# A change to a kernel

A Trainium2 kernel in Tile for eight cores. Each change is traced through the code before it is run; then its result is given, and at the end why.

## The inputs

From the reference program:

~~~python
D_MODEL = 1024
BATCH = 1
SEQ = 1024
DEPTH = 1
D_MIX = D_MODEL
CONV_CH = D_MIX // 2
CONV_GROUPS = 8
N_HEADS = 8
HEAD_DIM = 64
ATT_CH = N_HEADS * HEAD_DIM
CONV_WIDTH = 31
GRID_W = 64
MAX_KH = 8
KW = 16
EPS = 1e-6
PROJ_OUT = 3 * CONV_CH + 4 * ATT_CH
kernel_name = "hybrid_conformer_conv_natten_block"
_first_inputs = setup_float32
_narrow_inputs = setup_float32
_drawn_inputs = setup_float32
def setup_float32(seed: int = 0) -> dict:
    key = jax.random.key(0)
    ks = jax.random.split(key, 16)
    f32 = jnp.float32
    nrm = lambda k, s: jax.random.normal(k, s, f32)
    return {
        "x": nrm(ks[0], (BATCH, SEQ, D_MODEL)),
        "ln_g": 1.0 + 0.01 * nrm(ks[1], (DEPTH, D_MODEL)),
        "w_in": nrm(ks[2], (DEPTH, D_MODEL, PROJ_OUT)) * D_MODEL ** -0.5,
        "b_in": 0.01 * nrm(ks[3], (DEPTH, PROJ_OUT)),
        "dw_w": nrm(ks[4], (DEPTH, CONV_WIDTH, CONV_CH)) * CONV_WIDTH ** -0.5,
        "dw_b": 0.01 * nrm(ks[5], (DEPTH, CONV_CH)),
        "cln_g": 1.0 + 0.01 * nrm(ks[6], (DEPTH, CONV_CH)),
        "cln_b": 0.01 * nrm(ks[7], (DEPTH, CONV_CH)),
        "pw_w": nrm(ks[8], (DEPTH, CONV_CH, CONV_CH)) * CONV_CH ** -0.5,
        "pw_b": 0.01 * nrm(ks[9], (DEPTH, CONV_CH)),
        "rpb": 0.02 * nrm(ks[10], (DEPTH, N_HEADS, 2 * MAX_KH - 1, 2 * KW - 1)),
        "gn_conv_g": 1.0 + 0.01 * nrm(ks[11], (DEPTH, CONV_CH)),
        "gn_att_g": 1.0 + 0.01 * nrm(ks[12], (DEPTH, ATT_CH)),
        "w_out": nrm(ks[13], (DEPTH, D_MIX, D_MODEL)) * D_MIX ** -0.5,
        "final_g": 1.0 + 0.01 * nrm(ks[14], (D_MODEL,)),
    }
def setup_float32(seed=0):
    import zlib
    import numpy as np
    out = dict(_first_inputs(seed))
    spreads = {}
    factors = {'ln_g': 5.827,
     'dw_b': 29.293,
     'cln_g': 62.635,
     'cln_b': 64.0,
     'pw_b': 45.797,
     'rpb': 8.0,
     'gn_conv_g': 62.548,
     'gn_att_g': 64.0,
     'final_g': 33.043,
     'b_in': 6.355}
    for name, (base, spread) in spreads.items():
        noise = np.random.default_rng([zlib.crc32(name.encode()), seed]).standard_normal(out[name].shape)
        drawn = base * np.exp(spread * noise) if base else spread * noise
        out[name] = __import__('jax').numpy.asarray(drawn.astype(out[name].dtype))
    for name, factor in factors.items():
        out[name] = (out[name] * factor).astype(out[name].dtype)
    return out
def setup_float32(seed=0):
    out = dict(_narrow_inputs(seed))
    wider = {'cln_g': 8.97,
     'cln_b': 9.09,
     'pw_b': 8.93,
     'gn_conv_g': 8.89,
     'gn_att_g': 9.11,
     'final_g': 6.47}
    for name, times in wider.items():
        mean = out[name].mean()
        out[name] = (mean + times * (out[name] - mean)).astype(out[name].dtype)
    return out
def setup_float32(seed=0):
    import zlib
    import numpy as np
    out = dict(_drawn_inputs(seed))
    spreads = {}
    factors = {}
    for name, (base, spread) in spreads.items():
        noise = np.random.default_rng([zlib.crc32(name.encode()), seed]).standard_normal(out[name].shape)
        drawn = base * np.exp(spread * noise) if base else spread * noise
        out[name] = __import__('jax').numpy.asarray(drawn.astype(out[name].dtype))
    for name, factor in factors.items():
        out[name] = (out[name] * factor).astype(out[name].dtype)
    return out
def setup_inputs():
    return {k: jnp.asarray(v).astype(jnp.bfloat16) for k, v in setup_float32(0).items()}
~~~

## The kernel

This version passes the check below. Lines that stand in the diff are not repeated here, as marked.

~~~python
from concourse import mybir, bass
from concourse.replica_groups import logical_to_physical_core_id, get_dma_mask_from_physical
AF = mybir.ActivationFunctionType
ALU = mybir.AluOpType
BF = mybir.dt.bfloat16
F32 = mybir.dt.float32
EPS = 1e-6
EIGHT = ("core_a", "core_b", "hbm")
MASK = 30000.0
def input_shard_spec():
    return {
        "x": (None, EIGHT, None),
        "dw_w": (None, None, EIGHT),
        "dw_b": (None, EIGHT),
        "gn_att_g": (None, EIGHT),
        "gn_conv_g": (None, EIGHT),
        "rpb": (None, EIGHT, None, None),
    }
def kernel(tc, ins, outs):
    nc = tc.nc
    out = outs[0]
    with tc.sbuf_pool(name="sbuf", bufs=1) as sb, tc.psum_pool(name="ps", bufs=8) as pp:
        _body(tc, nc, ins, out, sb, pp)
def _body(tc, nc, ins, out, sb, pp):
    V, S, G, T = nc.vector, nc.scalar, nc.gpsimd, nc.tensor
    cnt = [0]
    def psf():
        cnt[0] += 1
        return pp.tile([128, 512], F32, name=f"ps{cnt[0]}", tag="ps")
    def psb():
        cnt[0] += 1
        return pp.tile([128, 1024], BF, name=f"ps{cnt[0]}", tag="ps")
    def st(shape, dt, name):
        return sb.tile(shape, dt, name=name)
    def ts(out, in0, s1, s2, op0, op1=None, eng=V):
        if op1 is None:
            eng.tensor_scalar(out=out, in0=in0, scalar1=s1, scalar2=None, op0=op0)
        else:
            eng.tensor_scalar(out=out, in0=in0, scalar1=s1, scalar2=s2, op0=op0, op1=op1)
    def tt(out, in0, in1, op, eng=V):
        eng.tensor_tensor(out=out, in0=in0, in1=in1, op=op)
    hn = [st([128, 2, 8, 128], BF, f"hn{i}") for i in range(4)]
    hm = [st([128, 2, 128], BF, f"hm{i}") for i in range(4)]
    uR = st([128, 4, 128], BF, "uR")
    zR = st([128, 4, 128], BF, "zR")
    yA = [st([128, 4, 64], BF, f"yA{w}") for w in range(2)]
# ... lines 47 to 94 stand in the diff
        ones512 = st([128, 128], BF, "ones512")
        V.memset(ones512[:], 1.0 / 512)
        rm = st([128, 12], BF, "rm")
        V.memset(rm[:], MASK)
        for p in range(4):
# ... lines 100 to 105 stand in the diff
        ssb = st([128, 1], F32, "ssb")
        ss = st([128, 1], F32, "ss")
        rstd = st([128, 1], F32, "rstd")
        S.activation(junk[:], xs[:, 512:1024], AF.Square, accum_out=ssa[:])
        V.tensor_tensor_reduce(out=junk2[:], in0=xs[:, 0:512], in1=xs[:, 0:512], scale=1.0, scalar=0.0, op0=ALU.mult, op1=ALU.add, accum_out=ssb[:])
# ... lines 111 to 156 stand in the diff
        pps = psb()
# ... lines 158 to 178 stand in the diff
        V.tensor_copy(dt_[:], di[:])
        cm = [st([128, 48], BF, f"cm{w}") for w in range(2)]
        for w in range(2):
            o1 = (ALU.is_lt, -8.5) if w == 0 else (ALU.is_gt, 7.5)
            o2 = (ALU.is_gt, 7.5) if w == 0 else (ALU.is_lt, -8.5)
            esl = slice(24, 48) if w == 0 else slice(0, 24)
            tmp = st([128, 24], BF, f"cmt{w}")
            ts(cm[w][:], dt_[:], o1[1], MASK, o1[0], ALU.mult)
            ts(tmp[:], dt_[:, esl], o2[1], MASK, o2[0], ALU.mult)
            tt(cm[w][:, esl], cm[w][:, esl], tmp[:], ALU.add)
        NK = [384, 512, 512, 384]
        OFF = [0, 384, 896, 1408]
        D0 = [4, 0, 0, 0]
        DN = [8, 12, 12, 8]
# ... lines 193 to 199 stand in the diff
        V.tensor_copy(pair[:, 0:64], id2[:])
        V.tensor_copy(pair[:, 64:128], id2[:])
        bd = st([128, 8, 16], BF, "bd")
# ... lines 203 to 216 stand in the diff
            be = 40 if w == 0 else 0
            for j in range(4):
                src = gr if j in (1, 2) else gt
                n = DN[j]
                d = slice(D0[j], D0[j] + n)
                nA = n * 32
                tt(tb[w][:, OFF[j]:OFF[j] + nA].rearrange("p (r c) -> p r c", c=32), src[:, d, 8:40],
                   cm[w][:, 8:40].unsqueeze(1).to_broadcast([128, n, 32]), ALU.add)
# ... lines 225 to 320 stand in the diff
            S.activation(rr[:], lr[:], AF.Exp, scale=-0.5)
            oz = st([64, 512], BF, f"oz{w}")
            tt(oz[:].rearrange("p (r c) -> p r c", c=32), a[0:64, :].rearrange("p (r c) -> p r c", c=32),
               zs[0:64, :].rearrange("p (r c) -> p r c", c=64)[:, :, 32 * w:32 * w + 32], ALU.mult)
            yT = st([64, 512], BF, f"yT{w}")
            tt(yT[:], oz[:], rr[:], ALU.mult)
# ... lines 327 to 379 stand in the diff
            ct[name] = st([128, 4, 128], dt, name)
            return ct[name]
        def bc4(ap):
            return ap.unsqueeze(1).to_broadcast([128, 4, 128])
        def ct1():
            mu = psf()
            for j in range(4):
                T.matmul(mu[:, 0:128], ones512[:], uR[:, j, :], start=(j == 0), stop=(j == 3))
            tt(t4("cent")[:], uR[:], bc4(mu[:, 0:128]), ALU.subtract)
            tt(t4("cent2")[:], ct["cent"][:], ct["cent"][:], ALU.mult)
        def ct2():
            vr = psf()
            for j in range(4):
# ... lines 393 to 422 stand in the diff
            lg = st([128, 128], F32, "lg")
            S.activation(lg[:], gs[:, 0:128], AF.Ln, bias=eps[:])
            rg = st([128, 128], BF, "rg")
            S.activation(rg[:], lg[:], AF.Exp, scale=-0.5)
            rgv = rg[:].rearrange("p (r w c) -> p w r c", r=2, w=2)
            for w in range(2):
# ... lines 429 to 446 stand in the diff
            fp = psf()
            T.matmul(fp[:, 0:1], pair[:], fs[:], start=True, stop=True)
            fr = st([128, 1], F32, f"fr{w}")
# ... lines 450 to 507 stand in the diff
~~~

## The check

Each version is built for the chip and then run in the instruction-level simulator with its race detector on. The run must end, and the outputs must be finite and agree with the reference within bounds. A version can fail by a data race, a semaphore race, a deadlock, NaN or inf, wrong values, a read of memory that it has not written, or a refusal by the build. The simulator fills memory that was never written with NaN and refuses most reads of bytes that still belong to an earlier tile. Tile gives a tile its slot at its first write; tiles of one tag take their slots in the order in which the code first writes them, while other ready work may be reordered; a deadlock over slots is found when the kernel is built.

## Change 1, to the kernel above

~~~diff
--- before.py
+++ after.py
@@ -47,48 +47,51 @@
     ev = [st([128, 8, 512], BF, f"ev{w}") for w in range(2)]
     mine = [st([128, 512], BF, f"mine{w}") for w in range(2)]
     with tc.manual_schedule(), tc.collective(replica_groups=[list(range(8))],
-                                             shared_outs=[t[:] for t in hn + [uR, zR] + yA + ev], sems=10) as cc:
+                                             shared_outs=[t[:] for t in hn + [uR, zR] + yA + ev], sems=12) as cc:
         xs = st([128, 1024], BF, "xs")
         nc.sync.dma_start(out=xs[:, 0:512], in_=ins["x"][0, :, 0:512])
         nc.scalar.dma_start(out=xs[:, 512:1024], in_=ins["x"][0, :, 512:1024])
+        S.preload_act_table_set("natural_log_exp_and_others")
         rp = st([15, 31], BF, "rp")
-        NROW = 44
+        NROW = 48
         prow = st([NROW, 128], BF, "prow")
         lrow = st([8, 128], BF, "lrow")
         V.memset(prow[:], 0.0)
-        nc.scalar.dma_start(out=lrow[:], in_=ins["ln_g"][0].rearrange("(k p) -> k p", p=128))
-        nc.scalar.dma_start(out=rp[:], in_=ins["rpb"][0, 0])
-        nc.scalar.dma_start(out=prow[11:42, 0:64], in_=ins["dw_w"][0])
-        S.preload_act_table_set("natural_log_exp_and_others")
+        nc.sync.dma_start(out=rp[:], in_=ins["rpb"][0, 0])
+        nc.sync.dma_start(out=lrow[:], in_=ins["ln_g"][0].rearrange("(k p) -> k p", p=128))
         pid = nc.sync.partition_id()
         csl = bass.ds(pid * 64, 64)
         wv = ins["w_in"][0].rearrange("(k p) (b c) -> p k b c", p=128, b=7)
         wqkv = st([128, 8, 192], BF, "wqkv")
         wab = st([128, 8, 128], BF, "wab")
         wz = st([128, 8, 128], BF, "wz")
-        for b in range(3):
-            nc.sync.dma_start(out=wqkv[:, :, 64 * b:64 * b + 64], in_=wv[:, :, 3 + b, csl])
-        nc.sync.dma_start(out=prow[0:7, 0:64], in_=ins["b_in"][0].rearrange("(b c) -> b c", b=7)[:, csl])
-        for b in range(2):
-            nc.sync.dma_start(out=wab[:, :, 64 * b:64 * b + 64], in_=wv[:, :, b, csl])
-        for i, nm in enumerate(("dw_b", "gn_att_g", "gn_conv_g")):
-            nc.sync.dma_start(out=prow[7 + i:8 + i, 0:64], in_=ins[nm][0:1])
+        pid2 = nc.scalar.partition_id()
+        csl2 = bass.ds(pid2 * 64, 64)
+        E = nc.dram_tensor("rpb_pad", [16, 80], BF)
+        rpp = st([16, 80], BF, "rpp")
+        V.memset(rpp[:], MASK)
+        nc.sync.dma_start(out=wab[:, :, 64:128], in_=wv[:, :, 1, csl])
+        warm = st([128, 512], BF, "warm")
+        V.memset(warm[:], 0.0)
+        def heat(n):
+            wp = psf()
+            for _ in range(n):
+                T.matmul(wp[:], warm[:, 0:128], warm[:], start=True, stop=True)
+        heat(7)
         ident = st([128, 128], BF, "ident")
         G.memset(ident[:], 1.0)
         G.affine_select(out=ident[:], in_=ident[:], pattern=[[-1, 128]], compare_op=ALU.is_equal, fill=0.0, base=0, channel_multiplier=1)
         flip = st([128, 4, 32], BF, "flip")
         G.memset(flip[:], 1.0)
-        G.affine_select(out=flip[:], in_=flip[:], pattern=[[-32, 4], [1, 32]], compare_op=ALU.is_equal, fill=0.0, base=-31, channel_multiplier=1)
+        G.affine_select(out=flip[:], in_=flip[:], pattern=[[32, 4], [1, 32]], compare_op=ALU.is_equal, fill=0.0, base=-127, channel_multiplier=1)
         di = st([128, 48], mybir.dt.int32, "di")
         for p in range(4):
             G.iota(di[32 * p:32 * p + 32, :], pattern=[[1, 48]], base=-8, channel_multiplier=-1)
         eps = st([128, 1], F32, "eps")
         V.memset(eps[:], EPS)
-        rpp = st([15, 80], BF, "rpp")
-        V.memset(rpp[:], MASK)
         u2 = st([128, 528], BF, "u2")
         V.memset(u2[:, 0:8], 0.0)
-        V.memset(u2[:, 519:528], 0.0)
+        V.memset(u2[:, 520:528], 0.0)
         m2 = st([128, 128], BF, "m2")
         V.memset(m2[0:64, :], 1.0 / 64)
         V.memset(m2[64:128, :], EPS / 64)
@@ -100,6 +103,14 @@
             V.memset(rm[32 * p:32 * p + 32, p:p + 8], 0.0)
         vp = st([128, 10, 128], BF, "vp")
         V.memset(vp[:, :, 64:128], 1.0)
+        ts(rpp[0:15, 24:55], rp[:], -1.0, None, ALU.mult)
+        nc.sync.dma_start(out=E[:, :], in_=rpp[:])
+        nc.sync.dma_start(out=wab[:, :, 0:64], in_=wv[:, :, 0, csl])
+        nc.sync.dma_start(out=prow[0:7, 0:64], in_=ins["b_in"][0].rearrange("(b c) -> b c", b=7)[:, csl])
+        nc.sync.dma_start(out=prow[12:43, 0:64], in_=ins["dw_w"][0])
+        nc.sync.dma_start(out=wqkv[:, :, 128:192], in_=wv[:, :, 5, csl])
+        for i, nm in enumerate(("dw_b", "gn_att_g", "gn_conv_g")):
+            nc.sync.dma_start(out=prow[7 + i:8 + i, 0:64], in_=ins[nm][0:1])
         junk = st([128, 512], F32, "junk")
         junk2 = st([128, 512], BF, "junk2")
         ssa = st([128, 1], F32, "ssa")
@@ -111,46 +122,51 @@
         lps = psb()
         T.transpose(lps[:, 0:8], lrow[:], ident[0:8, 0:8])
         lng = st([128, 8], F32, "lng")
-        V.tensor_copy(lng[:], lps[:, 0:8])
         tt(ss[:], ssa[:], ssb[:], ALU.add)
         S.activation(rstd[:], ss[:], AF.Ln, bias=eps[:], scale=1.0 / 1024)
         S.activation(rstd[:], rstd[:], AF.Exp, scale=-0.5)
+        gf0 = st([128, 960], BF, "gf0")
+        nc.scalar.dma_start(out=gf0[:], in_=bass.AP(E[:, :].tensor, 0, [[80, 4], [1, 32], [1, 960]]))
         dhi = st([128, 128], BF, "dhi")
         dlo = st([128, 128], BF, "dlo")
         ts(dhi[:], ident[:], rstd[:], None, ALU.mult)
         V.scalar_tensor_tensor(out=dlo[:], in0=ident[:], scalar=rstd[:], in1=dhi[:], op0=ALU.mult, op1=ALU.subtract)
+        V.tensor_copy(lng[:], lps[:, 0:8])
         for half in range(2):
             ps = psf()
             for kk in range(4):
                 k = half * 4 + kk
                 for n_, d_ in enumerate((dhi, dlo)):
                     T.matmul(ps[:, 128 * kk:128 * kk + 128], xs[:, 128 * k:128 * k + 128], d_[:], start=(n_ == 0), stop=(n_ == 1))
+            if half == 1:
+                heat(4)
             for i in range(2):
                 pi = half * 2 + i
                 tt(hm[pi][:], ps[:, 256 * i:256 * i + 256].rearrange("p (k t) -> p k t", k=2),
                    lng[:, 2 * pi:2 * pi + 2].unsqueeze(2).to_broadcast([128, 2, 128]), ALU.mult)
                 inc = cc.remote_dma_broadcast_einops(hn[pi][:], hm[pi][:], remote_sem=cc.sems[pi], repeat="R p k t -> S p k R t")
                 cc.wait_inc(cc.sems[pi], inc, acquire=[hn[pi][:]])
-        nc.sync.dma_start(out=wz[:, :, 0:64], in_=wv[:, :, 6, csl])
-        nc.sync.dma_start(out=wz[:, :, 64:128], in_=wv[:, :, 2, csl])
-        E = nc.dram_tensor("rpb_pad", [15, 80], BF)
-        ts(rpp[:, 24:55], rp[:], -1.0, None, ALU.mult)
-        nc.sync.dma_start(out=E[:, :], in_=rpp[:])
-        gf0 = st([128, 12, 48], BF, "gf0")
-        for p in range(4):
-            src = bass.AP(E[:, :].tensor, (3 - p) * 80, [[1, 32], [80, 12], [1, 48]])
-            nc.sync.dma_start(out=gf0[32 * p:32 * p + 32], in_=src)
+        gate = st([1, 2], BF, "gate")
+        S.copy(gate[:], hm[3][0:1, 0, 0:2])
+        for b in range(2):
+            nc.scalar.dma_start(out=wqkv[:, :, 64 * b:64 * b + 64], in_=wv[:, :, 3 + b, csl2])
+        nc.scalar.dma_start(out=wz[:, :, 0:64], in_=wv[:, :, 6, csl2])
+        nc.scalar.dma_start(out=wz[:, :, 64:128], in_=wv[:, :, 2, csl2])
         pw = st([128, 4, 512], BF, "pw")
-        nc.sync.dma_start(out=pw[:], in_=ins["pw_w"][0].rearrange("(p j) n -> p j n", j=4))
+        nc.scalar.dma_start(out=pw[:], in_=ins["pw_w"][0].rearrange("(p j) n -> p j n", j=4))
         cgb = st([128, 12], BF, "cgb")
-        for i, nm in enumerate(("cln_g", "cln_b", "pw_b")):
-            nc.sync.dma_start(out=cgb[:, 4 * i:4 * i + 4], in_=ins[nm][0].rearrange("(p j) -> p j", j=4))
+        for i, nm in enumerate(("cln_g", "cln_b")):
+            nc.scalar.dma_start(out=cgb[:, 4 * i:4 * i + 4], in_=ins[nm][0].rearrange("(p j) -> p j", j=4))
+        pbr = st([1, 512], BF, "pbr")
+        nc.scalar.dma_start(out=pbr[:], in_=ins["pw_b"][0:1])
+        ones1 = st([1, 128], BF, "ones1")
+        G.memset(ones1[:], 1.0)
         wo = [st([128, 4, 1024], BF, f"wo{i}") for i in range(2)]
         for i in range(2):
-            nc.sync.dma_start(out=wo[i][:], in_=ins["w_out"][0, 512 * i:512 * i + 512].rearrange("(p j) n -> p j n", j=4))
+            nc.scalar.dma_start(out=wo[i][:], in_=ins["w_out"][0, 512 * i:512 * i + 512].rearrange("(p j) n -> p j n", j=4))
         gf = st([128, 512], BF, "gf")
         for h in range(2):
-            nc.sync.dma_start(out=gf[64 * h:64 * h + 64, :], in_=ins["final_g"][512 * h:512 * h + 512].partition_broadcast(64))
+            nc.scalar.dma_start(out=gf[64 * h:64 * h + 64, :], in_=ins["final_g"][512 * h:512 * h + 512].partition_broadcast(64))
         id2 = st([128, 64], BF, "id2")
         tt(id2[:], ident[:, 0:64], ident[:, 64:128], ALU.add)
         V.tensor_copy(prow[:, 64:128], prow[:, 0:64])
@@ -158,21 +174,20 @@
         T.transpose(pps[:, 0:NROW], prow[:], ident[0:NROW, 0:NROW])
         pc = st([128, NROW], F32, "pc")
         V.tensor_copy(pc[:], pps[:, 0:NROW])
-        wq = st([128, 16, 2], BF, "wq")
+        wq = st([128, 17, 2], BF, "wq")
         for s in range(2):
             sl = slice(64 * s, 64 * s + 64)
-            src = pc[sl, 10 + s:42 + s].rearrange("p (m o) -> p m o", o=2)
             for o in range(2):
-                V.tensor_copy(wq[sl, :, o], src[:, :, 1 - o])
-        cw = st([128, 32, 64], BF, "cw")
-        tt(cw[:], id2[:].unsqueeze(1).to_broadcast([128, 32, 64]),
-           wq[:].rearrange("p m o -> p (m o)").unsqueeze(2).to_broadcast([128, 32, 64]), ALU.mult, eng=G)
+                c0 = 12 - o - s
+                ts(wq[sl, :, o], pc[sl, c0:c0 + 34].rearrange("p (m o) -> p m o", o=2)[:, :, 0], 0.5, None, ALU.mult)
+        cw = st([128, 34, 64], BF, "cw")
+        tt(cw[:], id2[:].unsqueeze(1).to_broadcast([128, 34, 64]),
+           wq[:].rearrange("p m o -> p (m o)").unsqueeze(2).to_broadcast([128, 34, 64]), ALU.mult, eng=G)
         bz = st([128, 3], F32, "bz")
         for (o, col, gcol) in ((0, 6, 8), (64, 2, 9)):
             sl = slice(o, o + 64)
             V.tensor_copy(bz[sl, 0:1], pc[sl, col:col + 1])
-            ts(bz[sl, 1:2], pc[sl, gcol:gcol + 1], 0.5, None, ALU.mult)
-            ts(bz[sl, 2:3], pc[sl, col:col + 1], 0.5, None, ALU.mult)
+            V.tensor_copy(bz[sl, 1:2], pc[sl, gcol:gcol + 1])
         hbb = st([128, 1], F32, "hbb")
         ts(hbb[:], pc[:, 1:2], 0.5, None, ALU.mult)
         dt_ = st([128, 48], F32, "dt_")
@@ -193,7 +208,10 @@
         BP = [0, 0, 4, 8]
         tb = [st([128, 1792], BF, f"tb{w}") for w in range(2)]
         for w in range(2):
-            V.memset(tb[w][:], MASK)
+            for j in range(4):
+                b0 = OFF[j] + DN[j] * 32
+                lo, hi = (0, BP[j]) if BP[j] else (DN[j], 16)
+                V.memset(tb[w][:, b0 + 8 * lo:b0 + 8 * hi], MASK)
         idp = st([128, 128], BF, "idp")
         V.tensor_copy(idp[:].rearrange("p (w r c) -> p r w c", w=2, c=32), ident[:].rearrange("p (r w c) -> p r w c", w=2, c=32))
         pair = st([128, 128], F32, "pair")
@@ -203,14 +221,12 @@
         V.memset(bd[:], 1.0 / 64)
         G.affine_select(out=bd[:], in_=bd[:], pattern=[[-16, 8], [0, 16]], compare_op=ALU.is_ge, fill=0.0, base=0, channel_multiplier=1)
         G.affine_select(out=bd[:], in_=bd[:], pattern=[[16, 8], [0, 16]], compare_op=ALU.is_ge, fill=0.0, base=15, channel_multiplier=-1)
-        for w in range(2):
-            V.memset(ev[w][:], 0.0)
         gt = st([128, 12, 48], BF, "gt")
         gr = st([128, 12, 48], BF, "gr")
         def table_flip():
             for i in range(2):
                 gps = psf()
-                T.matmul(gps[:, 0:288], flip[:].rearrange("p a b -> p (a b)"), gf0[:, 6 * i:6 * i + 6].rearrange("p d e -> p (d e)"), start=True, stop=True)
+                T.matmul(gps[:, 0:288], flip[:].rearrange("p a b -> p (a b)"), gf0[:].rearrange("p (d e) -> p d e", e=80)[:, 6 * i:6 * i + 6, 0:48], start=True, stop=True)
                 S.copy(gt[:, 6 * i:6 * i + 6].rearrange("p d e -> p (d e)"), gps[:, 0:288])
             tt(gr[:], gt[:], rm[:].unsqueeze(2).to_broadcast([128, 12, 48]), ALU.add)
         def table(w):
@@ -225,96 +241,131 @@
                 bo = OFF[j] + nA + 8 * BP[j]
                 tt(tb[w][:, bo:bo + 8 * n].rearrange("p (r c) -> p r c", c=8), src[:, d, be:be + 8],
                    cm[w][:, be:be + 8].unsqueeze(1).to_broadcast([128, n, 8]), ALU.add)
-        pqk = [psf(), psf()]
+        table_flip()
+        heat(4)
+        table(0)
+        table(1)
         pv = psf()
         pab = [psf(), psf()]
         pwp = st([128, 4, 4, 128], BF, "pwp")
+        H = [slice(0, 512), slice(512, 1024)]
         def hk(k):
             return hn[k // 2][:, k % 2].rearrange("p r t -> p (r t)")
-        def proj(p, wt, k, n=512):
+        for k in range(8):
+            ho = hk(k).rearrange("p (n o) -> p o n", o=2)
+            for b in (1, 0):
+                for s_ in range(2):
+                    T.matmul(pab[b][64 * s_:64 * s_ + 64, :], wab[:, k, 64 * b:64 * b + 64], ho[:, 1 - s_], start=(k == 0), stop=(k == 7))
             for hf in range(2):
-                o = p[hf][:] if isinstance(p, list) else p[64 * hf:64 * hf + 64, :]
-                T.matmul(o, wt[:, k, :] if n == 128 else wt, hk(k)[:, 512 * hf:512 * hf + 512], start=(k == 0), stop=(k == 7))
-        for i in range(4):
-            ks = (2 * i, 2 * i + 1)
-            if i == 2:
-                table_flip()
-            for k in ks:
-                proj(pqk, wqkv[:, k, 0:128], k)
-            for k in ks:
-                proj(pv, wqkv[:, k, 128:192], k)
-            for k in ks:
-                proj(pab, wab[:, k, :], k)
-        table(0)
-        table(1)
+                T.matmul(pv[64 * hf:64 * hf + 64, :], wqkv[:, k, 128:192], hk(k)[:, H[hf]], start=(k == 0), stop=(k == 7))
+        th = st([128, 512], BF, "th")
+        S.preload_act_table_set("exp_and_others")
+        S.activation(th[:], pab[1][:], AF.Tanh, bias=hbb[:], scale=0.5)
+        S.preload_act_table_set("natural_log_exp_and_others")
+        ts(th[:], th[:], 1.0, None, ALU.add)
+        V.scalar_tensor_tensor(out=u2[:, 8:520], in0=pab[0][:], scalar=pc[:, 0:1], in1=th[:], op0=ALU.add, op1=ALU.mult)
         qT = st([64, 1024], BF, "qT")
         kT = st([64, 1024], BF, "kT")
         vs = st([128, 512], BF, "vs")
-        th = st([64, 1024], BF, "th")
-        ah = st([64, 1024], BF, "ah")
-        H = [slice(0, 512), slice(512, 1024)]
-        for hf in range(2):
+        vb = st([128, 2, 8, 8], BF, "vb")
+        def qk(hf):
+            p = psf()
+            for k in range(8):
+                T.matmul(p[:], wqkv[:, k, 0:128], hk(k)[:, H[hf]], start=(k == 0), stop=(k == 7))
+            return p
+        def qk_evac(hf, p):
+            S.activation(kT[:, H[hf]], p[64:128, :], AF.Identity, bias=pc[64:128, 4:5])
             ts(qT[:].rearrange("p (w r c) -> p r w c", w=2, c=32)[:, 8 * hf:8 * hf + 8],
-               pqk[hf][0:64, :].rearrange("p (r w c) -> p r w c", w=2, c=32), pc[0:64, 3:4], -0.125, ALU.add, ALU.mult)
-            S.activation(kT[:, H[hf]], pqk[hf][64:128, :], AF.Identity, bias=pc[64:128, 4:5])
-        ts(vs[:].rearrange("p (w r c) -> p r w c", w=2, c=32), pv[:].rearrange("p (r w c) -> p r w c", w=2, c=32),
-           pc[:, 5:6], None, ALU.add)
-        vb = st([128, 2, 8, 8], BF, "vb")
-        vsv = vs[:].rearrange("p (w r c) -> p w r c", w=2, c=32)
-        V.tensor_copy(vb[:, 0], vsv[:, 1, :, 0:8])
-        V.tensor_copy(vb[:, 1], vsv[:, 0, :, 24:32])
-        S.preload_act_table_set("exp_and_others")
-        for hf in range(2):
-            S.activation(th[:, H[hf]], pab[hf][64:128, :], AF.Tanh, bias=hbb[64:128, :], scale=0.5)
-            ts(ah[:, H[hf]], pab[hf][0:64, :], pc[0:64, 0:1], 0.5, ALU.add, ALU.mult)
-        ts(th[:], th[:], 1.0, None, ALU.add)
-        thv = th[:].rearrange("p (n o) -> p n o", o=2)
-        ahv = ah[:].rearrange("p (n o) -> p n o", o=2)
-        tt(u2[0:64, 8:520], thv[:, :, 1], ahv[:, :, 1], ALU.mult)
-        tt(u2[64:128, 7:519], thv[:, :, 0], ahv[:, :, 0], ALU.mult)
+               p[0:64, :].rearrange("p (r w c) -> p r w c", w=2, c=32), pc[0:64, 3:4], -0.125, ALU.add, ALU.mult)
+        def v_evac():
+            ts(vs[:].rearrange("p (w r c) -> p r w c", w=2, c=32), pv[:].rearrange("p (r w c) -> p r w c", w=2, c=32),
+               pc[:, 5:6], None, ALU.add)
+            vsv = vs[:].rearrange("p (w r c) -> p w r c", w=2, c=32)
+            V.tensor_copy(vb[:, 0], vsv[:, 1, :, 0:8])
+            V.tensor_copy(vb[:, 1], vsv[:, 0, :, 24:32])
+        pvt = [None]
+        def v_transpose():
+            pvt[0] = psb()
+            for w in range(2):
+                for rb in range(2):
+                    i = 2 * w + rb
+                    T.transpose(pvt[0][:, 128 * i:128 * i + 128], vs[:, 256 * w + 128 * rb:256 * w + 128 * rb + 128], ident[:])
+            for w in range(2):
+                for hf in range(2):
+                    T.transpose(pvt[0][64 * hf:64 * hf + 64, 512 + 64 * w:576 + 64 * w], vb[64 * hf:64 * hf + 64, w].rearrange("p r c -> p (r c)"),
+                                ident[64 * hf:64 * hf + 64, 64 * hf:64 * hf + 64])
+        def vp_evac():
+            for w in range(2):
+                S.copy(vp[:, 5 * w:5 * w + 4, 0:64].rearrange("p (h r) c -> p r h c", h=2),
+                       pvt[0][:, 256 * w:256 * w + 256].rearrange("p (r h c) -> p r h c", r=2, h=2))
+            V.tensor_copy(vp[:].rearrange("p (w k) c -> p w k c", w=2)[:, :, 4, 0:64], pvt[0][:, 512:640].rearrange("p (w c) -> p w c", w=2))
         kv = kT[:].rearrange("p (r c) -> p r c", c=64)
         A0 = [0, 0, 1, 2]
         NA = [2, 3, 3, 2]
         pj = {}
+        pts = {}
         av = {}
-        def scores(w, j):
+        sp = {}
+        def s_mm(w, j):
             bc = 32 if w == 0 else 24
-            n, off, na, a0 = NK[j], OFF[j], NA[j], A0[j]
-            s_ps = psf()
+            n, na, a0 = NK[j], NA[j], A0[j]
+            s_ps = sp[w, j] = psf()
             lq = qT[:, 512 * w + 128 * j:512 * w + 128 * j + 128]
+            nr = 12 if j == 0 else 16
             T.matmul(s_ps[:, 0:128 * na], lq, kv[:, 4 * a0:4 * (a0 + na), 32 * w:32 * w + 32], start=True, stop=True)
-            T.matmul(s_ps[:, 128 * na:n], lq, kv[:, :, bc:bc + 8], start=True, stop=True)
+            if j == 0:
+                T.matmul(s_ps[:, 256:320], lq, kv[:, 0:8, bc:bc + 8], start=True, stop=True)
+            else:
+                T.matmul(s_ps[:, 128 * na:n], lq, kv[:, :, bc:bc + 8], start=True, stop=True)
+        def smax(w, j):
+            n, off = NK[j], OFF[j]
+            m = 320 if j == 0 else n
             sbj = st([128, n], F32, f"s{w}{j}")
             mx = st([128, 1], F32, f"mx{w}{j}")
-            V.tensor_tensor_reduce(out=sbj[:], in0=s_ps[:, 0:n], in1=tb[w][:, off:off + n], scale=1.0, scalar=3.0e38,
+            V.tensor_tensor_reduce(out=sbj[:, 0:m], in0=sp[w, j][:, 0:m], in1=tb[w][:, off:off + m], scale=1.0, scalar=3.0e38,
                                    op0=ALU.add, op1=ALU.min, accum_out=mx[:])
             p_ = st([128, n], BF, f"p{w}{j}")
-            S.activation(p_[:], sbj[:], AF.Exp, bias=mx[:], scale=-1.0)
+            S.activation(p_[:, 0:m], sbj[:, 0:m], AF.Exp, bias=mx[:], scale=-1.0)
             pj[w, j] = p_
+        def scores(w, j):
+            s_mm(w, j)
+            smax(w, j)
         def pv_(w, j):
             n, na, a0 = NK[j], NA[j], A0[j]
+            ptp = psb()
+            for c in range(na):
+                T.transpose(ptp[:, 128 * c:128 * c + 128], pj[w, j][:, 128 * c:128 * c + 128], ident[:])
+            m = 64 if j == 0 else 128
+            T.transpose(ptp[0:m, 128 * na:n], pj[w, j][:, 128 * na:128 * na + m], ident[:])
+            pts[w, j] = ptp
+        def pt_evac(w, j, eng):
+            n, na = NK[j], NA[j]
+            ptp = pts[w, j]
+            pt = pts[w, j] = st([128, n], BF, f"pt{w}{j}")
+            cp = V.tensor_copy if eng is V else S.copy
             if j == 0:
+                cp(pt[:, 0:256], ptp[:, 0:256])
+                cp(pt[0:64, 256:384], ptp[0:64, 256:384])
+            else:
+                cp(pt[:], ptp[:, 0:n])
+        def av_(w, j):
+            na, a0 = NA[j], A0[j]
+            if w not in av:
                 av[w] = psf()
-            ptp = psb()
-            for c in range(na + 1):
-                T.transpose(ptp[:, 128 * c:128 * c + 128], pj[w, j][:, 128 * c:128 * c + 128], ident[:])
-            pt = st([128, n], BF, f"pt{w}{j}")
-            if j % 2 == 0:
-                V.tensor_copy(pt[:], ptp[:, 0:n])
-            else:
-                S.copy(pt[:], ptp[:, 0:n])
-            return pt
-        def av_(w, j, pt):
-            na, a0 = NA[j], A0[j]
+            pt = pts[w, j]
             for c in range(na + 1):
                 ch = 5 * w + (a0 + c if c < na else 4)
-                T.matmul(av[w][:, 128 * j:128 * j + 128], vp[:, ch, :], pt[:, 128 * c:128 * c + 128], start=(c == 0), stop=(c == na))
-        def att_norm(w):
+                kk = slice(0, 64) if (j == 0 and c == na) else slice(0, 128)
+                T.matmul(av[w][:, 128 * j:128 * j + 128], vp[kk, ch, :], pt[kk, 128 * c:128 * c + 128], start=(c == 0), stop=(c == na))
+        an = {}
+        def an1(w):
             a = av[w]
             sq = st([128, 512], BF, f"sq{w}")
             S.activation(sq[:], a[:], AF.Square)
-            ms = psf()
+            ms = an[w] = psf()
             T.matmul(ms[:], m2[:], sq[:], start=True, stop=True)
+        def an2(w):
+            ms, a = an[w], av[w]
             lr = st([64, 512], F32, f"lr{w}")
             S.activation(lr[:], ms[0:64, :], AF.Ln)
             rr = st([64, 512], BF, f"rr{w}")
@@ -327,53 +378,48 @@
             inc = cc.remote_dma_broadcast_einops(yA[w][:], yT[:].rearrange("p (s f) -> p s f", s=8), remote_sem=cc.sems[6 + w],
                                                  rearrange="R (p j) S f -> S (R p) j f", sizes={"j": 4})
             cc.wait_inc(cc.sems[6 + w], inc, acquire=[yA[w][:]])
-        zg = st([128, 1024], BF, "zg")
+        zc = st([128, 1024], BF, "zc")
+        ze = st([128, 1024], F32, "ze")
         zt = st([128, 1024], BF, "zt")
         zs = st([128, 1024], BF, "zs")
-        def zproj(hf):
-            pz = psf()
-            for k in range(8):
-                T.matmul(pz[:], wz[:, k, :], hk(k)[:, H[hf]], start=(k == 0), stop=(k == 7))
-            S.activation(zt[:, H[hf]], pz[:], AF.Tanh, bias=bz[:, 2:3], scale=0.5)
-            ts(zg[:, H[hf]], pz[:], bz[:, 0:1], bz[:, 1:2], ALU.add, ALU.mult)
-        zproj(0)
-        zproj(1)
-        S.preload_act_table_set("natural_log_exp_and_others")
-        scores(0, 0)
-        pvt = psb()
-        for w in range(2):
-            for rb in range(2):
-                i = 2 * w + rb
-                T.transpose(pvt[:, 128 * i:128 * i + 128], vs[:, 256 * w + 128 * rb:256 * w + 128 * rb + 128], ident[:])
-        for w in range(2):
-            for hf in range(2):
-                T.transpose(pvt[64 * hf:64 * hf + 64, 512 + 64 * w:576 + 64 * w], vb[64 * hf:64 * hf + 64, w].rearrange("p r c -> p (r c)"),
-                            ident[64 * hf:64 * hf + 64, 64 * hf:64 * hf + 64])
-        scores(0, 1)
-        for w in range(2):
-            S.copy(vp[:, 5 * w:5 * w + 4, 0:64].rearrange("p (h r) c -> p r h c", h=2),
-                   pvt[:, 256 * w:256 * w + 256].rearrange("p (r h c) -> p r h c", r=2, h=2))
-            V.tensor_copy(vp[:, 5 * w + 4, 0:64], pvt[:, 512 + 64 * w:576 + 64 * w])
-        ts(zt[:], zt[:], 1.0, None, ALU.add)
-        tt(zs[:], zt[:], zg[:], ALU.mult)
-        inc = cc.remote_dma_broadcast_einops(zR[:], zs[64:128, :].rearrange("p (s f) -> p s f", s=8), remote_sem=cc.sems[4],
-                                             rearrange="R (p j) S f -> S (R p) j f", sizes={"j": 4})
-        cc.wait_inc(cc.sems[4], inc, acquire=[zR[:]])
-        for j in range(4):
-            G.tensor_copy(pwp[:, j], pw[:, j].rearrange("p (q o) -> p o q", o=4))
-        cgf = st([128, 12], F32, "cgf")
-        G.tensor_copy(cgf[:], cgb[:])
-        pcv = psf()
-        for m in range(16):
-            T.matmul(pcv[:], cw[:, 2 * m:2 * m + 2, :].rearrange("p o c -> p (o c)"), u2[:, m:m + 512], start=(m == 0), stop=(m == 15))
-        scores(0, 2)
+        zp = {}
+        def z_mm(hf, lo=0, hi=8):
+            if lo == 0:
+                zp[hf] = psf()
+            for k in range(lo, hi):
+                T.matmul(zp[hf][:], wz[:, k, :], hk(k)[:, H[hf]], start=(k == 0), stop=(k == 7))
+        def z1(hf):
+            ts(zc[:, H[hf]], zp[hf][:], bz[:, 0:1], -40.0, ALU.add, ALU.max)
+            S.activation(ze[:, H[hf]], zc[:, H[hf]], AF.Exp, scale=-1.0)
+            S.activation(ze[:, H[hf]], ze[:, H[hf]], AF.Ln, bias=1.0)
+            S.activation(zt[:, H[hf]], ze[:, H[hf]], AF.Exp, scale=-1.0)
+        def z2(hf):
+            V.scalar_tensor_tensor(out=zs[:, H[hf]], in0=zc[:, H[hf]], scalar=bz[:, 1:2], in1=zt[:, H[hf]], op0=ALU.mult, op1=ALU.mult)
+        def z_send():
+            inc = cc.remote_dma_broadcast_einops(zR[:], zs[64:128, :].rearrange("p (s f) -> p s f", s=8), remote_sem=cc.sems[4],
+                                                 rearrange="R (p j) S f -> S (R p) j f", sizes={"j": 4})
+            cc.wait_inc(cc.sems[4], inc, acquire=[zR[:]])
+        gx = st([128, 4, 128], BF, "gx")
+        bx = st([128, 4, 128], BF, "bx")
+        def pool_prep():
+            for j in range(4):
+                G.tensor_copy(pwp[:, j], pw[:, j].rearrange("p (q o) -> p o q", o=4))
+            G.tensor_copy(gx[:], cgb[:, 0:4].unsqueeze(2).to_broadcast([128, 4, 128]))
+            G.tensor_copy(bx[:], cgb[:, 4:8].unsqueeze(2).to_broadcast([128, 4, 128]))
+        cvp = []
+        def conv(lo, hi):
+            if lo == 0:
+                cvp.append(psf())
+            for m in range(lo, hi):
+                T.matmul(cvp[0][:], cw[:, 2 * m:2 * m + 2, :].rearrange("p o c -> p (o c)"), u2[:, m:m + 512], start=(m == 0), stop=(m == 16))
         uT = st([64, 1024], BF, "uT")
-        uTv = uT[:].rearrange("p (n o) -> p n o", o=2)
-        S.activation(uTv[:, :, 0], pcv[0:64, :], AF.Identity, bias=pc[0:64, 7:8])
-        ts(uTv[:, :, 1], pcv[64:128, :], pc[64:128, 7:8], None, ALU.add)
-        inc = cc.remote_dma_broadcast_einops(uR[:], uT[:].rearrange("p (s f) -> p s f", s=8), remote_sem=cc.sems[5],
-                                             rearrange="R (p j) S f -> S (R p) j f", sizes={"j": 4})
-        cc.wait_inc(cc.sems[5], inc, acquire=[uR[:]])
+        def u_send():
+            uTv = uT[:].rearrange("p (n o) -> p n o", o=2)
+            S.activation(uTv[:, :, 0], cvp[0][0:64, :], AF.Identity, bias=pc[0:64, 7:8])
+            ts(uTv[:, :, 1], cvp[0][64:128, :], pc[64:128, 7:8], None, ALU.add)
+            inc = cc.remote_dma_broadcast_einops(uR[:], uT[:].rearrange("p (s f) -> p s f", s=8), remote_sem=cc.sems[5],
+                                                 rearrange="R (p j) S f -> S (R p) j f", sizes={"j": 4})
+            cc.wait_inc(cc.sems[5], inc, acquire=[uR[:]])
         yc = st([128, 4, 2, 64], BF, "ycT")
         ct = {}
         def t4(name, dt=BF):
@@ -393,30 +439,28 @@
                 T.matmul(vr[:, 0:128], ones512[:], ct["cent2"][:, j, :], start=(j == 0), stop=(j == 3))
             lv = st([128, 128], F32, "lv")
             S.activation(lv[:], vr[:, 0:128], AF.Ln, bias=eps[:])
-            rv = st([128, 128], BF, "rv")
+            rv = ct["rv"] = st([128, 128], BF, "rv")
             S.activation(rv[:], lv[:], AF.Exp, scale=-0.5)
-            tt(t4("cn")[:], ct["cent"][:], bc4(rv[:]), ALU.mult)
-            v_ = t4("v_")
-            for j in range(4):
-                ts(v_[:, j], ct["cn"][:, j], cgf[:, j:j + 1], cgf[:, 4 + j:5 + j], ALU.mult, ALU.add)
-            ts(t4("vc")[:], v_[:], -40.0, None, ALU.max)
-        def ct3():
+        def ct2b():
+            tt(t4("cn")[:], ct["cent"][:], bc4(ct["rv"][:]), ALU.mult)
+            tt(t4("vg")[:], ct["cn"][:], gx[:], ALU.mult)
+            tt(t4("v_")[:], ct["vg"][:], bx[:], ALU.add)
+            ts(t4("vc")[:], ct["v_"][:], -40.0, None, ALU.max)
             e_ = t4("e_", F32)
             S.activation(e_[:], ct["vc"][:], AF.Exp, scale=-1.0)
             S.activation(e_[:], e_[:], AF.Ln, bias=1.0)
             S.activation(t4("sg")[:], e_[:], AF.Exp, scale=-1.0)
+        def ct3():
             tt(t4("ac")[:], ct["v_"][:], ct["sg"][:], ALU.mult)
+            pws = ct["pws"] = psf()
+            for jo in range(4):
+                T.matmul(pws[:, 128 * jo:128 * jo + 128], pbr[0:1, :].rearrange("q (p j) -> q j p", j=4)[:, jo], ones1[:], start=True, stop=False)
+                for j in range(4):
+                    T.matmul(pws[:, 128 * jo:128 * jo + 128], pwp[:, j, jo, :], ct["ac"][:, j, :], start=False, stop=(j == 3))
         def ct4():
-            pws = psf()
-            for jo in range(4):
-                for j in range(4):
-                    T.matmul(pws[:, 128 * jo:128 * jo + 128], pwp[:, j, jo, :], ct["ac"][:, j, :], start=(j == 0), stop=(j == 3))
-            yb = t4("yb")
-            for jo in range(4):
-                ts(yb[:, jo], pws[:, 128 * jo:128 * jo + 128], cgf[:, 8 + jo:9 + jo], None, ALU.add)
-            tt(t4("y2")[:], yb[:], yb[:], ALU.mult)
-            tt(t4("yz")[:], yb[:], zR[:], ALU.mult)
-        def ct5():
+            pv4 = ct["pws"][:].rearrange("p (j t) -> p j t", j=4)
+            S.activation(t4("y2")[:], pv4, AF.Square)
+            tt(t4("yz")[:], pv4, zR[:], ALU.mult)
             gs = psf()
             for j in range(4):
                 T.matmul(gs[:, 0:128], bd[:].rearrange("p a b -> p (a b)"), ct["y2"][:, j, :], start=(j == 0), stop=(j == 3))
@@ -429,18 +473,22 @@
                 tt(yc[:, :, w].rearrange("p j (r c) -> p j r c", r=2), ct["yz"][:].rearrange("p j (r w c) -> p w j r c", r=2, w=2)[:, w],
                    rgv[:, w].unsqueeze(1).to_broadcast([128, 4, 2, 32]), ALU.mult)
         op = {}
-        def out_conv(w):
+        def out_x(w):
             o = op[w] = psf()
             for h in range(2):
                 T.matmul(o[64 * h:64 * h + 64, :], idp[:, 64 * w:64 * w + 64], xs[:, 512 * h:512 * h + 512], start=True, stop=False)
+        def out_conv(w, stop=False):
+            o = op[w]
             for j in range(4):
                 for h in range(2):
-                    T.matmul(o[64 * h:64 * h + 64, :], yc[:, j, w, :], wo[0][:, j, 512 * h:512 * h + 512], start=False, stop=False)
-        def out_att(w):
+                    T.matmul(o[64 * h:64 * h + 64, :], yc[:, j, w, :], wo[0][:, j, 512 * h:512 * h + 512], start=False, stop=stop and j == 3)
+        def out_att(w, stop=False):
             o = op[w]
             for j in range(4):
                 for h in range(2):
-                    T.matmul(o[64 * h:64 * h + 64, :], yA[w][:, j, :], wo[1][:, j, 512 * h:512 * h + 512], start=False, stop=(j == 3))
+                    T.matmul(o[64 * h:64 * h + 64, :], yA[w][:, j, :], wo[1][:, j, 512 * h:512 * h + 512], start=False, stop=stop and j == 3)
+        def final(w):
+            o = op[w]
             fs = st([128, 1], F32, f"fs{w}")
             fj = st([128, 512], BF, f"fj{w}")
             S.activation(fj[:], o[:], AF.Square, accum_out=fs[:])
@@ -450,58 +498,107 @@
             S.activation(fr[:], fp[:, 0:1], AF.Ln, bias=eps[:], scale=1.0 / 1024)
             S.activation(fr[:], fr[:], AF.Exp, scale=-0.5)
             V.scalar_tensor_tensor(out=mine[w][:], in0=o[:], scalar=fr[:], in1=gf[:], op0=ALU.mult, op1=ALU.mult)
-            recv = cc.sems[8 + w]
-            for arm in tc.SwitchCoreId([mybir.EngineType.Pool], n=128):
+        def gather(w):
+            ov = out[0].rearrange("(R r w c) (h n) -> w h r c R n", R=8, r=2, w=2, h=2)
+            for arm in tc.SwitchCoreId([mybir.EngineType.Pool, mybir.EngineType.SP], n=128):
                 r = arm.logical % 8
                 root = arm.logical - r
                 pa = logical_to_physical_core_id(root)
-                if r != 0:
-                    cc.remote_dma(ev[w][:, r], mine[w][:], remote_sem=recv, pid=pa % 8, routing_id=arm.pa.rid,
-                                  dma_engine_mask=get_dma_mask_from_physical(logical_to_physical_core_id(arm.logical), pa))
-                else:
-                    cc.wait_inc(recv, 3 * 16 + 4 * 8, acquire=[ev[w][:]])
-        def store(w):
-            ov = out[0].rearrange("(R r w c) (h n) -> w h r c R n", R=8, r=2, w=2, h=2)
-            for own in (True, False):
                 for h in range(2):
-                    for r in range(2):
-                        ps_ = slice(64 * h + 32 * r, 64 * h + 32 * r + 32)
-                        eng = nc.sync if (r == 0 or w == 0) else nc.scalar
-                        if own:
-                            eng.dma_start(out=ov[w, h, r][:, 0, :], in_=mine[w][ps_, :])
-                        else:
-                            eng.dma_start(out=ov[w, h, r][:, 1:8, :], in_=ev[w][ps_, 1:8, :])
-        scores(0, 3)
-        p00 = pv_(0, 0)
-        scores(1, 0)
-        p01 = pv_(0, 1)
-        av_(0, 0, p00)
-        scores(1, 1)
-        p02 = pv_(0, 2)
-        av_(0, 1, p01)
+                    recv = cc.sems[8 + 2 * w + h]
+                    hp = slice(64 * h, 64 * h + 64)
+                    if r != 0:
+                        cc.remote_dma(ev[w][hp, r], mine[w][hp, :], remote_sem=recv, pid=pa % 8, routing_id=arm.pa.rid,
+                                      dma_engine_mask=get_dma_mask_from_physical(logical_to_physical_core_id(arm.logical), pa))
+                    else:
+                        cc.wait_inc(recv, 3 * 16 + 4 * 8, acquire=[ev[w][hp]])
+                if r == 0:
+                    for own in (True, False):
+                        for h in range(2):
+                            for rr in range(2):
+                                ps_ = slice(64 * h + 32 * rr, 64 * h + 32 * rr + 32)
+                                if own:
+                                    nc.sync.dma_start(out=ov[w, h, rr][:, 0, :], in_=mine[w][ps_, :])
+                                else:
+                                    nc.sync.dma_start(out=ov[w, h, rr][:, 1:8, :], in_=ev[w][ps_, 1:8, :])
+        pq0 = qk(0)
+        v_evac()
+        qk_evac(0, pq0)
+        v_transpose()
+        conv(0, 8)
+        vp_evac()
+        s_mm(0, 0)
+        smax(0, 0)
+        conv(8, 13)
+        s_mm(1, 0)
+        smax(1, 0)
+        conv(13, 17)
+        pv_(0, 0)
+        pool_prep()
+        pq1 = qk(1)
+        u_send()
+        pt_evac(0, 0, S)
+        qk_evac(1, pq1)
+        av_(0, 0)
+        pv_(1, 0)
+        pt_evac(1, 0, S)
+        z_mm(0, 0, 3)
         ct1()
-        scores(1, 2)
-        p03 = pv_(0, 3)
-        av_(0, 2, p02)
+        s_mm(0, 1)
+        av_(1, 0)
+        smax(0, 1)
+        z_mm(0, 3, 5)
         ct2()
-        scores(1, 3)
-        p10 = pv_(1, 0)
-        av_(0, 3, p03)
-        att_norm(0)
-        p11 = pv_(1, 1)
-        av_(1, 0, p10)
+        s_mm(0, 2)
+        z_mm(0, 5, 8)
+        smax(0, 2)
+        ct2b()
+        s_mm(0, 3)
+        pv_(0, 1)
+        z1(0)
+        smax(0, 3)
+        pt_evac(0, 1, V)
+        z_mm(1, 0, 4)
+        pv_(0, 2)
+        av_(0, 1)
+        pt_evac(0, 2, V)
         ct3()
-        p12 = pv_(1, 2)
-        av_(1, 1, p11)
+        z_mm(1, 4, 8)
+        pv_(0, 3)
+        av_(0, 2)
+        z2(0)
+        z1(1)
+        pt_evac(0, 3, V)
+        z2(1)
+        z_send()
         ct4()
-        p13 = pv_(1, 3)
-        av_(1, 2, p12)
-        av_(1, 3, p13)
-        att_norm(1)
-        ct5()
+        av_(0, 3)
+        s_mm(1, 1)
+        smax(1, 1)
+        an1(0)
+        s_mm(1, 2)
+        smax(1, 2)
+        an2(0)
+        s_mm(1, 3)
+        pv_(1, 1)
+        smax(1, 3)
+        pt_evac(1, 1, S)
+        av_(1, 1)
+        out_x(0)
         out_conv(0)
+        out_att(0, True)
+        pv_(1, 2)
+        final(0)
+        gather(0)
+        pt_evac(1, 2, V)
+        av_(1, 2)
+        pv_(1, 3)
+        pt_evac(1, 3, S)
+        av_(1, 3)
+        an1(1)
+        an2(1)
+        out_x(1)
         out_conv(1)
-        out_att(0)
-        store(0)
-        out_att(1)
-        store(1)
+        out_att(1, True)
+        final(1)
+        gather(1)
~~~

### Trace

1. Hunks in order.
 - Setup: `sems` 10 to 12; loads reordered over sync and scalar; `prow` and NROW 44 to 48; `E`/`rpp` 16 rows; new `warm`/`heat`; `flip` base -127; `u2` edge memset 520:528.
 - `rpp` scaling and the `E` write come earlier; `dw_w` goes to `prow[12:43]`.
 - `lng` copy later; `gf0` becomes one [128,960] scalar-queue load; `gate`; weight loads move to scalar; `pbr`, `ones1`.
 - `wq` 17x2, `cw` 34 wide, `bz` unscaled.
 - `tb` memset in parts; the `ev` memset is removed; `table_flip` reads strided `gf0`.
 - The q/k projection, the v transpose and conv become functions; the attention, z and channel functions are split anew; j=0 uses 320 of 384 columns.
 - ct stages use `gx`, `bx`, and a bias matmul.
 - `final`/`gather` replace `store`; gather uses sems 8 to 11; new issue order.

2. Does the `gf0` load stay in `E`? `bass.AP(..., 0, [[80, 4], [1, 32], [1, 960]])` has maximum 240+31+959 = 1230, below 1280. `rpp` [16,80] is memset to MASK, and rows 0:15, columns 24:55 take -rp, so all 1280 elements are written before the read. Partition 32p+i holds E[p+d, i+e] for e<48, where i+e ≤ 78 stays in its row. `flip` selects k = 127-32a-b = 32(3-a)+(31-b), so p=3-a and i=31-b; the old form had block a at offset (3-a)*80, which is the same value. The source has shape [4,32,960] against destination [128,960], with equal element counts and order; whether the builder demands equal ranks is not shown. The writer is on sync and the reader on scalar; the dependency is on the same DRAM tensor, which Tile tracks.

3. Convolution: does every tap meet the right row? c0 = 12-o-s; `pc[sl, c0:c0+34]` reaches at most column 46 of 48. wq[s,m,o] = 0.5*pc[12+2m-o-s], tap t = 2m-o-s. First: m=0,o=1,s=1 gives row 10, zero. Last: m=16,o=0,s=0 gives row 44, zero; taps 0..30 are rows 12..42, as loaded. In `pab`, s_=0 takes odd tokens and s_=1 even ones. Input position is 2(n+m-8)+1-s = (2n+o)+t-15, a centred width-31 filter. `u2[:, m:m+512]` ends at 528 for m=16; columns 0:8 and 520:528 are zero and 8:520 come from the STT. The 0.5 moved into `wq` and matches (1+tanh). This holds.

4. Are `pab` groups disturbed by each other's start? s_=0 writes partitions 0-63 and s_=1 64-127 of one bank. The Trainium skill's PSUM page says first_mm clears per bank and written quadrant, so the two groups are independent. The same holds for `pv`.

5. j=0 narrowing. `s_mm` writes 0:256 and 256:320; `smax` reads 0:320; `p_[:, 0:320]` is written. `pv_` transposes two full chunks and `pj[:, 256:320]` into `ptp[0:64, 256:384]`. `pt_evac` copies 0:256 and `[0:64, 256:384]`; `av_` uses kk 0:64 for the last chunk. No unwritten byte is read. Rows 0..63 of chunk 4 are the first 8 key rows times 8 columns, from the hf=0 transposes of `vb`. Previously the other 64 were at MASK, so softmax is unchanged.

6. `tb` coverage: j=0 band 0:256, edge 256:320 filled, 320:384 memset; j=1 rows 0..11 filled, 12..15 memset; j=2 rows 4..15 filled, 0..3 memset; j=3 rows 8..15 filled, 0..7 memset. Complete.

7. Are half-0 scores safe before `qk(1)`? `s_mm(0,0)` and `s_mm(1,0)` read q rows 0..3 and key rows 0..7, all in `qk_evac(0, pq0)`. `s_mm(0,1)` comes after `qk_evac(1, pq1)`. Values come from `pv`, which covers both halves. Closed.

8. Do eight slots of tag `ps` suffice in issue order? The projection phase holds pv, pab0, pab1. After `vp_evac` only cvp is held; `qk(1)` makes cvp, ptp00, pq1: three. At `s_mm(0,3)`, `pv_(0,1)`: av0, av1, zp0, s03, ptp01: five. At `ct3` then `pv_(0,3)`: av0, av1, zp1, pws, ptp03: five. The tail holds av, ms, scores, op: fewer than eight. Heat tiles have no later accessor. Each release precedes, in program order, the allocation that could need it, so no slot cycle.

9. z path: zc = max(z+b, -40); exp(40) is about 2e17, finite; ln then exp(-) gives sigmoid; `z2` multiplies zc, gain, sigmoid. `bz[:,1:2]` lost its 0.5, correct since sigmoid is whole. Columns 0 and 1 are written on both halves; column 2 is no longer read.

10. Channel stages: `cgf` has no remaining printed use. `gx`/`bx` come from `cgb[:, 0:8]`, both loaded; columns 8:12 are never read. `pbr` strided by j gives bias p*4+jo, the same layout as the old `cgb`. The K=1 matmul carries start=True and four more accumulate; the next jo's start clears bits of the bank, but the earlier columns are finished and the skill says data stays. ACT and VectorE both read `pws`; Tile serializes a same-bank pair. One extra bf16 rounding in `vg` is small beside the existing ones.

11. Gather: recv = sems[8+2w+h], indices 8..11 of 12, each with one wait. Seven senders each send [64,512] per half; the wait stays 3*16+4*8 = 80. Does halving partitions change increments? The `dma_engine_mask` of each send is computed from the two cores alone, not from the partitions, so the engine count likely does not shrink. Senders write `ev[w][hp, 1..7]`; the root reads only 1:8 after the acquire, and column 0 goes from `mine`. So the removed memset leaves no unwritten read. Stores are now only at r==0; other cores previously wrote zeros and their own block, which could not have matched the reference, so their output cannot be what is compared.

12. Could Pool order deadlock across cores? Every core sends and waits hn[0..3], then u, z, y0, gather 0, y1, gather 1 in the same order, each send ahead of its wait. The root's wait in gather 0 needs others' gather 0 sends, which depend on y0 alone. Closed.

13. Act tables: Tanh sits between two preloads; the rest is Ln, Exp, Square, Identity and copies, as before. SBUF growth is a few KiB (`ze`, `gx`, `bx`, `warm`, `gf0`), small.

14. Every changed count closes. The riskiest new access is the root's `ev[w][ps_, 1:8, :]` store inside a two-engine switch, closed by `acquire=[ev[w][hp]]` per half; residual doubt lies in the three-dimensional `gf0` source and in non-root outputs left unwritten. The forecast is a pass.

Verdict before the run: it passes the check (chance of passing: 75 in 100).

### Result

The version passed the check.

## Why change 1 passed

A near version read memory that it had not written, or went out of bounds:

~~~text
concourse.bass_interp.WorkerFailure: Worker process crashed during simulation: 1 (exit code 1), 2 (exit code 1), 3 (exit code 1), 4 (exit code 1), 5 (exit code 1), 6 (exit code 1), 7 (exit code 1), 8 (exit code 1)
Worker 1 raised RuntimeError: Attempt to read data for sbuf tensor zR_109 (id: 15) accessed memory that's uninitialized
(The other workers' errors are in this exception's `raised`, and on stderr.)
~~~

From that version to this one:

~~~diff
--- before.py
+++ after.py
@@ -567,14 +567,14 @@
         pv_(0, 3)
         av_(0, 2)
-        ct4()
         z2(0)
         z1(1)
         pt_evac(0, 3, V)
+        z2(1)
+        z_send()
+        ct4()
         av_(0, 3)
         s_mm(1, 1)
         smax(1, 1)
         an1(0)
-        z2(1)
-        z_send()
         s_mm(1, 2)
         smax(1, 2)
~~~

The easiest place to break is `zR`. It is filled only by the push in `z_send`, and `ct4` reads it in `tt(t4("yz")[:], pv4, zR[:], ALU.mult)`. By the settled rule, `cc.wait_inc(cc.sems[4], inc, acquire=[zR[:]])` executes nothing by itself; of this core's accesses of `zR`, only those that come later in the code wait for the count. Call order in the script is therefore what protects the read. In this version `z2(1)` and `z_send()` stand ahead of `ct4()`, so the multiply waits until the eight pushes have landed.

The near version called `ct4()` before `z2(1)` and `z_send()`. No announced wait on `zR` preceded the multiply, so nothing held it, and the read met bytes that no push had written. Its message, "sbuf tensor zR_109 ... accessed memory that's uninitialized", names that tensor; the multiply is the only read of `zR` in the code, so it is the reader. The differing lines move just these calls.

The same rule covers the neighbours: `u_send()` precedes `ct1()`, the first reader of `uR`, and `an2(0)` precedes `out_att(0, True)`, which reads `yA[0]`. What the early read would return on a chip was not run; nothing in the code would order it there either.

The trace in hindsight. The forecast was right, but no step decided this risk: the trace never sets `ct4`'s read of `zR` against `z_send`. Step 12 comes nearest, listing sends against waits but no reader.

Step 12 is false twice. "depend on y0 alone": `mine[0]` also takes `out_conv(0)`, whose `yc` is built from `uR` and `zR`. "Every core sends and waits" for the gathers: sends stand under `if r != 0`, and only the other arm announces the wait. The no-deadlock finding survives.

Step 14 names the `ev` store as the riskiest access; the near run points to `zR`. The pass settles both its doubts, the three-dimensional `gf0` source and unwritten non-root outputs, for this check only. Step 11's remark on which output is compared was inferred.

To carry over. When a reordering moves a stage that reads a buffer filled by other cores, check that the send and its `wait_inc` with that buffer in `acquire=` stand earlier in the code than the first read, because only later accesses wait.
